# A change to a kernel

A Trainium2 kernel in raw Bass. Each change is traced through the code before it is run; then its result is given, and at the end why.

## The inputs

From the reference program:

~~~python
D_MODEL = 1024
BATCH = 1
SEQ = 2048
DEPTH = 1
EXPAND = 2
D_MIX = EXPAND * D_MODEL
D_CONV = D_MIX // 2
D_GMLP = D_MIX - D_CONV
CONV_GROUPS = 8
CONV_GROUP_DIM = D_CONV // CONV_GROUPS
GMLP_HEADS = 8
GMLP_HEAD_DIM = D_GMLP // GMLP_HEADS
CONV_WIDTH = 31
CONV_HALF = CONV_WIDTH // 2
CHUNK = 128
EPS = 1e-6
D_IN = 3 * D_CONV + 3 * D_GMLP
SPLITS = (D_CONV, 2 * D_CONV, 3 * D_CONV, 3 * D_CONV + D_GMLP, 3 * D_CONV + 2 * D_GMLP)
_first_inputs = first_inputs
_narrow_inputs = first_inputs
D_MIX_2 = D_MODEL
HYENA_WIDTH = D_MIX_2 // 2
POOL_WIDTH = D_MIX_2 - HYENA_WIDTH
HYENA_ORDER = 2
N_DIRECTIONS = 2
SHORT_CONV = 3
FILTER_EMB = 33
FILTER_BANDS = (FILTER_EMB - 1) // 2
FILTER_HIDDEN = 64
FAST_DECAY_PCT = 0.3
SLOW_DECAY_PCT = 1.5
DECAY_TARGET = 1e-2
POOL_WINDOWS = (2, 4, 8, 16)
POOL_GROUP = POOL_WIDTH // len(POOL_WINDOWS)
HYENA_IN = (HYENA_ORDER + 1) * HYENA_WIDTH
PROJ_WIDTH = HYENA_IN + HYENA_WIDTH + 2 * POOL_WIDTH
GRID_W = 64
ATT_HEADS = 8
def setup_inputs(seed=0):
    out = dict(first_inputs(seed))
    for name, value in second_inputs(seed + 1).items():
        if name != "x":
            out[name + "_2"] = value
    for name, value in third_inputs(seed + 2).items():
        if name != "x":
            out[name + "_3"] = value
    return out
def setup_inputs(seed=0):
    import zlib
    import numpy as np
    out = dict(_drawn_inputs(seed))
    spreads = {}
    factors = {'b_out_3': 8.0}
    for name, (base, spread) in spreads.items():
        noise = np.random.default_rng([zlib.crc32(name.encode()), seed]).standard_normal(out[name].shape)
        drawn = base * np.exp(spread * noise) if base else spread * noise
        out[name] = __import__('jax').numpy.asarray(drawn.astype(out[name].dtype))
    for name, factor in factors.items():
        out[name] = (out[name] * factor).astype(out[name].dtype)
    return out
~~~

## The kernel

This version passes the check below. Parts that the changes do not touch are left out, as marked.

~~~python
import math
from contextlib import ExitStack
import numpy as np
import concourse.bass as bass
from concourse import mybir
F32 = mybir.dt.float32
F32R = mybir.dt.float32r
ACT = mybir.ActivationFunctionType
ALU = mybir.AluOpType
AXX = mybir.AxisListType.X
S_LEN = 2048
D = 1024
# ... lines 13 to 20 left out
    def up(self, ev):
        self.n[0] += self.step
        if self.c.counting:
            assert ev not in self.at, ev
            self.at[ev] = self.n[0]
        assert self.at[ev] == self.n[0], ev
        return self.sem, self.step
# ... lines 28 to 34 left out
    def wait_ge(self, sem, value):
        return self
    def then_inc(self, sem, value):
        return self
# ... lines 39 to 45 left out
        self.c, self.banks = c, banks
        self.restart()
        self.bank, self.before = {}, {}
# ... lines 49 to 53 left out
        self.before[key] = self.held.get(b)
        self.held[b] = key
        self.bank[key] = b
# ... lines 57 to 59 left out
def make_context(nc, ctx, A):
# ... lines 61 to 75 left out
    c.zb = ctx.enter_context(nc.sbuf_tensor("zeros", [128, 512], mybir.dt.bfloat16))
    base = (int(nc.sbuf_base) + 31) // 32 * 32
    c.P = [ctx.enter_context(nc.psum_tensor(f"ps{i}", [128, 512], F32)) for i in range(8)]
    c.banks = Banks(c, c.P)
# ... lines 80 to 97 left out
    c.ident = view("ident", take(128), 128)
    c.ones = view("ones", take(128), 128)
# ... lines 100 to 113 left out
    c.by_act, c.by_dve = sig("bank_read_by_act"), sig("bank_read_by_dve")
# ... lines 115 to 124 left out
def take_bank(e, c, key, banks=None):
    banks = banks or c.banks
    p = banks.take(key)
    before = banks.before[key]
# ... lines 129 to 134 left out
class Stream:
# ... lines 136 to 156 left out
    def high(self, e, n):
        c = self.c
        e.wait_ge(*c.w_raw[n % 2][self.blk, n])
        e.activation(self.H[:, n % self.ring, 0:1024], self.raw[:, n % 2, :], ACT.Copy).then_inc(*c.w_hi.up((self.blk, n)))
# ... lines 161 to 173 left out
    def rows(self, e, out, n, i):
# ... lines 175 to 184 left out
def out_half(e, c, p, KT, yh, yl, WO, h, before=None):
# ... lines 186 to 197 left out
def transform_constants():
# ... lines 199 to 217 left out
    wa = np.zeros((128, 2, 128))
    wb = np.zeros((128, 2, 128))
    for e in range(2):
        wa[e::2, e, :] = wk[:64]
        wb[:, e, e::2] = wai
    k["k_wa"] = wa.reshape(128, 256)
# ... lines 224 to 228 left out
    for b in range(32):
        for q in range(2):
            j = 2 * b + q
            re, im = slice(64 * q, 64 * q + 32), slice(64 * q + 32, 64 * q + 64)
            if j:
                th = TWO_PI * ((n2 * (j + 128 * k2)) % 4096) / 4096
                cs, sn = np.cos(th), np.sin(th)
                wx[re, b, 0, q], wx[im, b, 0, q] = cs, sn
                wx[re, b, 1, q], wx[im, b, 1, q] = -sn, cs
                wi[0, q, :, b, q, 0, :], wi[1, q, :, b, q, 0, :] = cs.T, -sn.T
                wi[0, q, :, b, q, 1, :], wi[1, q, :, b, q, 1, :] = sn.T, cs.T
# ... lines 240 to 256 left out
    L = S_LEN
# ... lines 258 to 272 left out
    ec = np.ones((4, 16))
# ... lines 274 to 282 left out
def window_constants():
# ... lines 284 to 294 left out
    reset = np.ones((1, 512), np.float32)
# ... lines 296 to 320 left out
def b1_layout(c):
    L = c.b1 = K()
    R0, R2, view, take = c.R0, c.R2, c.view, c.take
    param_cols(c)
    L.ss, L.rstd = view("b1_ss", take(16), 16), view("b1_rstd", take(16), 16)
    L.ms, L.cs = view("b1_ms", take(16), 16), view("b1_cs", take(8), 8)
    L.rows = [view(f"b1_x{i}", R0 + 16384 + i * 1024, 1024) for i in range(16)]
    L.wa = view("w_ada", R0, 8, 2048)
    L.xt = [view(f"x_t{tb}", o, 8, 512) for tb, o in enumerate((R2 + 10240, R2 + 14336, R0 + 16384, R0 + 24576))]
    L.wg = [view(f"w_gate{q}", R2 + 1024 * q, 8, 128) for q in range(2)]
# ... lines 331 to 333 left out
    L.W = Stream(c, 1, R2, 4, tiles, lambda n: 2 if n > 40 and n % 2 else 1)
    L.srow = view("ada_row", R2 + 8192, 2048)
    L.grow, L.brow = view("gate_row_sb", R2 + 10240, 1024), view("gate_bias", R2 + 11264, 1024)
    L.tmp = view("ht_tmp", R2 + 6144, 4, 512)
    L.junk = view("b1_junk", R2 + 6144, 1024)
    L.praw = view("par_raw", R2 + 8192, 4, 128)
    o = R2 + 10240
    L.AP = [view("conv_in0", o, 2080), view("conv_in1", o + 2080, 2080)]
    L.CV = view("conv_acc", o + 4160, 2048)
    L.sgt = view("b1_sig", o + 6208, 2, 512)
    L.ost = view("b1_ost", o + 7232, 2, 512)
    L.bst = view("v_stats", take(384), 16, 24)
    L.mv, L.rs = view("v_mv", take(32), 16, 2), view("v_rs", take(16), 16)
    L.s2 = view("x1_ss", take(32), 2, 16)
    L.WO = view("wo1", R0, 16, 2048, r=True)
    L.woraw = view("wo1_raw", R2 + 12288, 4, 1024)
    L.LD = view("o1_ld", R2, 4, 1024)
    L.BT, L.wsT = view("sg_bias", R2 + 4096, 8, 128), view("w_s_t", R2 + 5120, 8, 128)
    L.fg, L.gate = view("final_g", R2 + 6144, 1024), view("gate_b", R2 + 7168, 1024)
    p = [R2 + 8192, R2 + 12288]
    L.yh = [view(f"o1_yh{q}", p[q], 2, 1024, r=True) for q in range(2)]
    L.yl = [view(f"o1_yl{q}", p[q] + 2048, 2, 1024, r=True) for q in range(2)]
    L.sq = [view(f"o1_sq{q}", p[q] + 1024, 1024) for q in range(2)]
    L.red = [view(f"o1_red{q}", p[q] + 3072, 256) for q in range(2)]
    L.mu = [view(f"o1_mu{q}", p[q] + 3328, 128) for q in range(2)]
    L.rsd = [view(f"o1_rsd{q}", p[q] + 3456, 128) for q in range(2)]
    L.X, L.CB = view("o1_x", R2 + 16384, 1024), [L.LD[:, 0, :], view("o1_conv", R2 + 17408, 1024)]
    L.T = [view(f"o1_t{q}", p[q], 1024) for q in range(2)] * 8
    L.T[15] = L.CB[1]
    L.sq0 = view("o1_sq_first", p[0] + 2048, 1024)
    L.GR = c.nc.dram_tensor("gate_row", (1024,), F32, kind="Internal").ap()
    L.VR = c.nc.dram_tensor("v_rows", (S_LEN, D), F32, kind="Internal").ap()
    L.slots, n = [], 0
# ... lines 367 to 381 left out
    L.conv, jobs = {}, []
    for at, s in enumerate(L.slots):
        many = {"glu": 4, "a": 4, "gate": 4, "bg": 2, "u": 2, "v": 6, "conv": 62}.get(s[0], 0)
        L.conv[at], jobs = jobs[:many], jobs[many:]
        if s[0] == "conv":
            jobs = [(s[1], h, j) for h in range(2) for j in range(31)]
    L.conv_rest = jobs
    L.ostr, L.sgr, L.sg_user = {}, {}, {}
# ... lines 390 to 397 left out
    L.ost_at = {n: s for s, n in L.ostr.items()}
    sig, dsig = c.sig, c.dsig
    L.par_zero, L.par_ld, L.par_tr = sig("par_zero"), dsig("par_ld"), sig("par_turned")
    L.x_ld = [dsig(f"x_ld{q}") for q in range(4)]
    L.ost_out = [dsig(f"b1_out{q}", L.x_ld[q]) for q in range(2)]
    L.wa_ld = [dsig(f"w_ada_ld{q}") for q in range(2)]
    L.brow_ld = dsig("gate_bias_ld")
    L.stat, L.scaled = sig("b1_row_stats"), sig("b1_rows_scaled")
    L.ada, L.ms_done = sig("ada_done"), sig("ada_shift_scale")
    L.gate_st = dsig("gate_row_st")
    L.pads = sig("conv_pads")
    L.conv_step = sig("conv_step")
    L.cv_out = [dsig(f"conv_out{h}") for h in range(2)]
    L.ws_ld = [dsig(f"w_scale_ld{q}", s) for q, s in enumerate(L.wa_ld + [L.brow_ld, L.gate_st])]
    L.bn = sig("v_stats_done")
    L.wo_ld = [dsig(f"wo_ld{r}") for r in range(4)]
    L.wo_hi, L.wo_lo_dve, L.wo_lo_pool = sig("wo_hi"), sig("wo_lo_dve"), sig("wo_lo_pool")
    c.wo_ld, c.wo_hi, c.wo_lo_dve, c.wo_lo_pool = L.wo_ld, L.wo_hi, L.wo_lo_dve, L.wo_lo_pool
    L.mv_done, L.o_ld, L.c_ld = sig("v_mean_var"), [dsig(f"o1_ld{q}") for q in range(4)], dsig("o1_const_ld")
    L.o_act, L.o_dve, L.o_pool, L.o_pe = sig("o1_act"), sig("o1_dve"), sig("o1_pool"), sig("o1_pe")
    L.x_in = [dsig(f"x_in{q}", s) for q, s in enumerate(L.cv_out + L.o_ld[2:4])]
    L.cv_ld = [L.o_ld[0], dsig("o1_conv_ld", L.brow_ld)]
    L.xin, L.x1_st = dsig("o1_x_ld"), dsig("x1_st")
def b1_sp(e, c):
    L, A = c.b1, c.A
    e.dma_start(c.ident, A["k_ident"]).then_inc(*c.const_ld.up("ident"))
    e.dma_start(c.pair[:, :, :], A["k_pair"]).then_inc(*c.const_ld.up("pair"))
    w_ada = A["w_ada"][0]
    for i in range(16):
        e.dma_start(L.rows[i], A["x"][0][i * 128:(i + 1) * 128, :]).then_inc(*L.x_in[i // 4].up(i))
# ... lines 428 to 436 left out
    for q in range(4):
        if q == 3:
            L.W.load(e, 0)
        e.dma_start(L.wa[:, 2 * q:2 * q + 2, :], w_ada[256 * q:256 * q + 256, 0:2048].rearrange("(k p) n -> p k n", p=128)).then_inc(*L.ws_ld[q].up(q))
# ... lines 441 to 447 left out
    for at, s in enumerate(L.slots):
# ... lines 449 to 456 left out
        if s[0] == "v" and s[2] == 3 and s[3] % 4 == 2:
# ... lines 458 to 464 left out
            if i == 2:
                e.wait_ge(*c.proj[1, 44, ("v", 14)])
                e.wait_ge(*c.w_lo[1, 47])
                e.wait_ge(*L.ada["gate", 7])
# ... lines 469 to 478 left out
def b1_gate_part(e, c, q):
    L = c.b1
# ... lines 481 to 484 left out
    if q >= 2:
        e.wait_ge(*L.ada["gate", q - 2])
    e.dma_start(L.wg[q % 2], c.A["w_ada"][0][:, 2048 + 128 * q:2176 + 128 * q].rearrange("(k p) n -> p k n", p=128)).then_inc(*L.wa_ld[q % 2].up(q))
def b1_wo_load(e, c, k):
    L = c.b1
# ... lines 490 to 495 left out
    L = c.b1
    e.dma_start(L.CB[i % 2].rearrange("p (k t) -> p k t", k=8), by_channels(c.Y[0:8], i)).then_inc(*L.cv_ld[i % 2].up(("conv", i)))
def b1_gate_load(e, c, i):
    L = c.b1
    e.dma_start(L.LD[:, 1, :].rearrange("p (k t) -> p k t", k=8), by_channels(c.GD[0:8], i)).then_inc(*L.o_ld[1].up(i))
def b1_v_load(e, c, i):
    L = c.b1
    e.dma_start(L.LD[:, 2, :], L.VR[i * 128:(i + 1) * 128, :]).then_inc(*L.o_ld[2].up(i))
def b1_u_load(e, c, i):
    L = c.b1
    e.dma_start(L.LD[:, 3, :].rearrange("p (k t) -> p k t", k=8), by_channels(c.Y[8:16], i)).then_inc(*L.o_ld[3].up(i))
def b1_out_sp(e, c):
    L = c.b1
# ... lines 509 to 526 left out
            e.wait_ge(*L.o_pe["out", 14, 1])
            for j in range(1, 4):
                x1_load(e, c, j)
        if i:
            e.wait_ge(*L.x1_st[i - 1])
            e.wait_ge(*L.o_act["x1sq", i - 1])
        else:
            e.wait_ge(*L.o_pe["wsT", 1])
        e.dma_start(L.X, c.A["x"][0][i * 128:(i + 1) * 128, :]).then_inc(*L.xin.up(i))
    x1_load(e, c, 0)
    e.wait_ge(*L.o_pe["out", 15, 1])
    for j in range(4, 8):
        x1_load(e, c, j)
def b1_projected(c):
# ... lines 541 to 581 stand in the diff
        e.activation(c.HH[n // 8][:, n % 8, :], L.tmp[:, n % 4, :], ACT.Copy).then_inc(*c.ht_hi.up((1, n)))
    for s in L.slots:
        if s[0] == "w":
            for n in L.W.todo[s[1]]:
                if n < 2:
                    continue
                if n == 2:
                    e.wait_ge(*c.ht_lo_dve[1, 30])
                    e.wait_ge(*c.ht_lo_pool[1, 31])
                if n == 3:
                    e.wait_ge(*L.ada["rows"])
                L.W.free(e, n, lambda m: (m, 3) if m < 40 else (m - m % 2, ("v", 14)))
                L.W.high(e, n)
        elif s[0] in ("glu", "bg"):
# ... lines 596 to 603 left out
        elif s[0] in ("gate", "v"):
# ... lines 605 to 612 left out
            else:
# ... lines 614 to 616 left out
                e.activation(L.ost[:, r % 2, :], c.banks[s][:, :], ACT.Copy).then_inc(*c.by_act.up(s))
# ... lines 618 to 632 left out
def b1_ost_free(e, c, r):
    L = c.b1
    if r >= 2:
        e.wait_ge(*L.ost_out[r % 2][1, r - 2])
        before = L.ost_at[r - 2]
        if before[0] == "v":
            e.wait_ge(*L.bn[before[2], before[3], 1])
def b1_wo_high(e, c, k):
    L = c.b1
    e.wait_ge(*L.wo_ld[k % 4][1, k])
    e.activation(L.WO[:, k, 0:1024], L.woraw[:, k % 4, :], ACT.Copy).then_inc(*L.wo_hi.up((1, k)))
def b1_first_act(e, c, i):
    L, A = c.b1, c.A
# ... lines 646 to 650 left out
    elif i == 4:
        for g in range(2):
            e.wait_ge(*L.o_pe["wsT", g])
            e.activation(L.wsT[:, 4 * g:4 * g + 4, :].rearrange("p a b -> p (a b)"), c.banks["wsT", g][:, :], ACT.Copy) \
                .then_inc(*c.by_act.up(("wsT", g)))
    elif i == 6:
        b1_squares(e, c, 0)
        e.wait_ge(*L.mv_done[0])
        rsqrt(e, c, L.rs[:, 0:1], L.mv[:, 0, 1:2], 1.0, L.o_act, "rs0")
    elif i == 10:
        b1_norm_act(e, c, 0)
def b1_squares(e, c, i):
    L, q = c.b1, i % 2
# ... lines 664 to 671 left out
    e.activation(L.sq[q] if i else L.sq0, L.CB[q], ACT.Square).then_inc(*L.o_act.up(("sq", i)))
def b1_norm_act(e, c, i):
    L, q = c.b1, i % 2
# ... lines 675 to 684 left out
def b1_out_act(e, c):
    L, A = c.b1, c.A
    for s in b1_projected(c):
        e.wait_ge(*s)
    def high(i):
        q = i % 2
        e.wait_ge(*L.o_pool["u", i])
        e.activation(L.yh[q][:, 1, :], L.LD[:, 3, :], ACT.Copy).then_inc(*L.o_act.up(("h1", i)))
# ... lines 693 to 695 left out
        e.activation(L.yh[q][:, 0, :], L.CB[q], ACT.Copy).then_inc(*L.o_act.up(("h0", i)))
    def result(i):
        s, T = L.s2[:, 0, i:i + 1], L.T[i]
        e.wait_ge(*L.o_pool["x", i])
        e.activation(T, L.X, ACT.Square, accum_out=s).then_inc(*L.o_act.up(("xsq", i)))
        e.wait_ge(*L.o_act["xsq", i])
        rsqrt(e, c, s, s, 1.0 / D, L.o_act, ("s", i))
        e.wait_ge(*L.o_dve["x1", i])
        e.dma_start(c.X1[i * 128:(i + 1) * 128, :], L.X).then_inc(*L.x1_st.up(i))
        e.activation(T, L.X, ACT.Square, accum_out=L.s2[:, 1, i:i + 1]).then_inc(*L.o_act.up(("x1sq", i)))
# ... lines 706 to 712 left out
    rsqrt(e, c, L.rs[:, 1:16], L.mv[:, 1:16, 1:2].rearrange("p a b -> p (a b)"), 1.0, L.o_act, "rs")
    for i in range(16):
# ... lines 715 to 721 left out
        if i == 13:
            rsqrt(e, c, c.rstd2[:, 0:12], L.s2[:, 1, 0:12], 1.0 / D, L.o_act, "rstd2a")
# ... lines 724 to 729 left out
        x1_high(e, c, n)
    result(15)
def b1_dve(e, c):
    L, col = c.b1, c.col
    e.memset(c.ones, 1.0).then_inc(*c.const_ms.up("ones"))
    e.memset(c.eps, EPS).then_inc(*c.const_ms.up("eps"))
    e.memset(c.zb[:, :], 0.0).then_inc(*c.const_ms.up("zb"))
    e.memset(L.praw[:, :, :], 0.0).then_inc(*L.par_zero.up(0))
    def scaled(h):
        e.wait_ge(*L.stat[("rstd", h), 1])
        for i in range(8 * h, 8 * h + 8):
            e.tensor_scalar(L.rows[i], L.rows[i], L.rstd[:, i:i + 1], None, ALU.mult).then_inc(*L.scaled.up(i))
    def turned(tb):
# ... lines 743 to 765 stand in the diff
    def low(n):
        tb, k = n // 8, n % 8
        e.wait_ge(*c.ht_hi[1, n])
        if n == 24:
            e.wait_ge(*c.rows_tr[1, 31])
        e.tensor_tensor(c.HL[tb][:, k, :], L.tmp[:, n % 4, :], c.HH[tb][:, k, :], ALU.subtract) \
            .then_inc(*c.ht_lo_dve.up((1, n)))
    for tb in range(4):
        for k in range(8):
            n = 8 * tb + k
            e.wait_ge(*(c.by_dve if n % 2 else c.by_act)["ht", 1, n])
            if n >= 4:
                e.wait_ge(*(c.ht_lo_pool if n % 2 else c.ht_lo_dve)[1, n - 4])
            e.tensor_scalar(L.tmp[:, n % 4, :], L.xt[tb][:, k, :], L.ms[:, 8 + k:9 + k], L.ms[:, k:k + 1],
# ... lines 780 to 798 left out
    for at, s in enumerate(L.slots):
# ... lines 800 to 815 left out
        elif s[0] == "v":
            kind, n, g, i = s
            r = L.ostr[s]
            if (g == 2 and i) or (g == 3 and i == 0):
# ... lines 820 to 822 left out
                e.wait_ge(*L.ada["gate", q])
                e.tensor_tensor(L.grow[0:1, qs], c.banks["gate", q][0:1, 0:128], L.brow[0:1, qs], ALU.add).then_inc(*c.by_dve.up(("gate", q)))
            e.wait_ge(*c.by_act[s])
            for h in range(2):
                e.bn_stats(L.bst[:, i + h, 6 * g:6 * g + 6], L.ost[:, r % 2, h * 256:(h + 1) * 256]).then_inc(*L.bn.up((g, i, h)))
# ... lines 828 to 836 left out
    L = c.b1
    e.wait_ge(*L.wo_hi[1, k])
    e.tensor_tensor(L.WO[:, k, 1024:2048], L.woraw[:, k % 4, :], L.WO[:, k, 0:1024], ALU.subtract).then_inc(*done.up((1, k)))
def b1_first_dve(e, c, i):
    L = c.b1
    lbc = c.col("sg_ln_b")
    if i == 2:
        e.wait_ge(*L.bn[3, 0, 0])
        e.bn_aggr(L.mv[:, 0, :], L.bst[:, 0, :]).then_inc(*L.mv_done.up(0))
# ... lines 846 to 859 left out
def b1_sums(e, c, i):
    L, q = c.b1, i % 2
# ... lines 862 to 871 left out
    e.wait_ge(*L.o_act["sq", i])
    e.tensor_reduce(L.red[q][:, 128:256], (L.sq[q] if i else L.sq0).rearrange("p (k t) -> p t k", k=8), AXX, ALU.add) \
# ... lines 874 to 877 left out
    e.tensor_scalar(v, v, L.mv[:, i, 0:1], L.rs[:, i:i + 1], ALU.subtract, ALU.mult).then_inc(*L.o_dve.up(("v", i)))
def b1_norm_dve(e, c, i):
    L, q = c.b1, i % 2
# ... lines 881 to 883 left out
    mu, rsd, p = L.mu[q], L.rsd[q], c.banks["st", i]
    e.wait_ge(*L.o_pe["st", i])
    e.tensor_scalar(mu, p[:, 0:128], 1.0 / D, None, ALU.mult).then_inc(*L.o_dve.up(("mu", i)))
    e.wait_ge(*L.o_act["musq", i])
    e.scalar_tensor_tensor(rsd, p[:, 128:256], 1.0 / D, rsd, ALU.mult, ALU.subtract).then_inc(*c.by_dve.up(("st", i)))
    e.wait_ge(*c.by_dve["st", i])
# ... lines 890 to 905 left out
def b1_out_dve(e, c):
    L = c.b1
# ... lines 908 to 926 left out
    for i in range(1, 16):
        e.bn_aggr(L.mv[:, i, :], L.bst[:, i, :]).then_inc(*L.mv_done.up(i))
# ... lines 929 to 949 left out
    L = c.b1
# ... lines 951 to 993 left out
    L = c.b1
    vb, ug = L.LD[:, 2, :], L.LD[:, 3, :]
    e.wait_ge(*c.by_dve["sp", i, 1])
    e.wait_ge(*L.o_ld[3][i])
    e.tensor_tensor(ug, ug, vb, ALU.mult).then_inc(*L.o_pool.up(("u", i)))
def b1_pe(e, c):
    L = c.b1
    e.wait_ge(*c.const_ld["pair"])
    e.wait_ge(*c.const_ms["zb"])
    def params():
        p = take_bank(e, c, "par")
        e.wait_ge(*L.par_ld["cw1"])
        for t in range(4):
            e.transpose(p[:, t * 128:(t + 1) * 128], L.praw[:, t, :], c.ident).then_inc(*L.par_tr.up(t))
    def ada(q):
# ... lines 1009 to 1020 stand in the diff
            if tb >= 2 and c.banks.n % 8 == c.banks.bank["ada"]:
                c.banks.n += 1
            p = take_bank(e, c, ("ht", 1, 8 * tb + k))
# ... lines 1024 to 1031 stand in the diff
    turn(2)
    turn(3)
# ... lines 1034 to 1043 stand in the diff
            e.wait_ge(*(c.ht_lo_pool if k % 2 else c.ht_lo_dve)[1, 8 * tb + k])
            yield k
    for s in L.slots:
        if s[0] in ("glu", "a", "gate", "bg", "u"):
            kind, n, ch, tb = s
            p = take_bank(e, c, s)
            e.wait_ge(*c.w_lo[1, n])
            L.W.cols(e, p, n, tb, pieces(tb) if n == 0 else range(8)).then_inc(*c.proj.up((1, n, tb)))
        elif s[0] == "v":
            kind, n, g, i = s
            p = take_bank(e, c, s)
            e.wait_ge(*c.w_lo[1, n + 1])
            L.W.rows(e, p[:, 0:256], n, i)
            L.W.rows(e, p[:, 256:512], n, i + 1).then_inc(*c.proj.up((1, n, ("v", i))))
# ... lines 1058 to 1083 left out
    L = c.b1
# ... lines 1085 to 1104 left out
def b1_gate_row(e, c, q):
    L = c.b1
    p = take_bank(e, c, ("gate", q))
    e.wait_ge(*L.wa_ld[q % 2][q])
    for k in range(8):
        t = e.matmul(p[0:1, 0:128], L.cs[:, k:k + 1], L.wg[q % 2][:, k, :], start=k == 0, stop=k == 7)
    t.then_inc(*L.ada.up(("gate", q)))
def b1_first_pe(e, c, i):
    L = c.b1
    if i == 4:
        e.wait_ge(*L.c_ld["ws"])
        wsr = L.X.rearrange("p (a b) -> p a b", b=128)
        for g in range(2):
            p = take_bank(e, c, ("wsT", g))
            for j in range(4):
                t = e.transpose(p[:, j * 128:(j + 1) * 128], wsr[:, 4 * g + j, :], c.ident)
            t.then_inc(*L.o_pe.up(("wsT", g)))
    elif i == 6:
        for g in range(2):
            p = take_bank(e, c, ("sum", g))
            e.wait_ge(*c.by_act["wsT", g])
            e.matmul(p[:, :], c.ones, L.wsT[:, 4 * g:4 * g + 4, :], start=True, stop=True).then_inc(*L.o_pe.up(("sum", g)))
    elif i == 8:
        b1_means(e, c, 0)
def b1_means(e, c, i):
    L = c.b1
    p = take_bank(e, c, ("st", i))
    e.wait_ge(*L.o_dve["red", i, 1])
    e.matmul(p[:, 0:256], c.ones, L.red[i % 2], start=True, stop=True).then_inc(*L.o_pe.up(("st", i)))
# ... lines 1134 to 1140 left out
def x1_load(e, c, i):
# ... lines 1142 to 1144 left out
    e.dma_start(c.b2.rows[:, i % 8, :], c.X1[i * 128:(i + 1) * 128, :]).then_inc(*c.row_ld[i % 8].up((2, i)))
def x1_scaled(e, c, i):
    L = c.b2
    e.wait_ge(*c.row_ld[i % 8][2, i])
    e.wait_ge(*c.b1.o_act["rstd2a" if i < 12 else "rstd2", 1])
    e.tensor_scalar(L.rows[:, i % 8, :], L.rows[:, i % 8, :], c.rstd2[:, i:i + 1], None, ALU.mult).then_inc(*L.scaled.up(i))
def x1_turn(e, c, n):
    L, tb, k = c.b2, n // 8, n % 8
    p = take_bank(e, c, ("ht", 2, n))
    for j in range(4):
        if k == 0:
            e.wait_ge(*L.scaled[4 * tb + j])
        t = e.transpose(p[:, j * 128:(j + 1) * 128], L.rows[:, (4 * tb + j) % 8, k * 128:(k + 1) * 128], c.ident)
    t.then_inc(*c.rows_tr.up((2, n)))
def x1_high(e, c, n):
    tb, k, pre = n // 8, n % 8, c.col("pre_norm_g_2")
    e.wait_ge(*c.rows_tr[2, n])
    e.activation(c.HH[tb][:, k, :], c.banks["ht", 2, n][:, :], ACT.Copy, scale=pre[:, k:k + 1]).then_inc(*c.ht_hi.up((2, n)))
# ... lines 1163 to 1167 left out
def b2_layout(c):
    L = c.b2 = K()
# ... lines 1170 to 1173 left out
    L.W = Stream(c, 2, R2, 3, [(w_in, q * 128) for q in cols], lambda n: 1)
    o = R2 + 8192
    L.rows = view("b2_rows", o, 8, 1024)
    L.B = [view(f"b2_b{i}", o + 2064 * i, 2064) for i in range(4)]
    L.ost = view("b2_ost", o + 8256, 4, 512)
    L.ec = view("edge_counts", o + 10304, 4, 16)
    at_pw = c.take(512)
    L.pw = view("pool_w", at_pw, 4, 128)
    L.WF, L.Z, L.H = view("mlp_w", o + 8256, 3, 128), view("mlp_z", o + 8640, 512), view("mlp_h", o + 9152, 512)
    L.V, L.Q, L.fc = view("mlp_v", o + 9664, 512), view("mlp_q", at_pw, 512), view("mlp_fc", o + 10304, 8)
    L.GG = c.nc.dram_tensor("filter_hidden", (128, S_LEN), F32, kind="Internal").ap()
    L.slots = []
# ... lines 1186 to 1212 left out
    L.ostr = {}
# ... lines 1214 to 1217 left out
    L.pw_ld, L.ec_ld = dsig("pool_w_ld", B.wa_ld[0]), dsig("edge_ld", B.wa_ld[1])
    L.scaled = sig("b2_rows_scaled", B.scaled)
    L.pads, L.pool_step, L.taps = sig("b2_pads", B.pads), sig("pool_step"), sig("taps")
    L.mixed, L.turned = sig("pool_mixed", B.par_tr), sig("time_turned")
    L.st_out = dsig("time_out", B.cv_out[0])
    L.zero, L.m_ld, L.z_ld0, L.g_st = sig("mlp_zero"), dsig("mlp_ld"), dsig("mlp_z_ld", B.wa_ld[0]), dsig("hidden_st", B.par_ld)
    L.mlp_pe, L.mlp_dve, L.mlp_act = sig("mlp_pe"), sig("mlp_dve"), sig("mlp_act")
    L.TT, L.ST = L.B[2][:, 0:2048], L.B[3][:, 0:2048]
# ... lines 1226 to 1232 left out
    L.sq, L.pg = view("o2_sq", R0 + 47104, 1024), view("post_g", R0 + 48128, 1024)
    L.X = view("o2_x", R0 + 49152, 2, 1024)
    L.sm = view("o2_sum", c.base, 2, 128)
    L.st = view("o2_st", c.take(16), 2, 8)
# ... lines 1237 to 1307 left out
def b2_act(e, c):
    L, B = c.b2, c.b1
    for s in L.slots:
# ... lines 1311 to 1317 left out
        elif s[0] == "u":
# ... lines 1319 to 1325 left out
            e.activation(L.B[g % 2][:, 8 + tb * 512:8 + (tb + 1) * 512], c.banks[s][:, :], ACT.Copy).then_inc(*c.by_act.up(s))
        elif s[0] in ("zp", "zh"):
# ... lines 1328 to 1336 left out
            if r == 1:
                rsqrt(e, c, c.rstd2[:, 12:16], B.s2[:, 1, 12:16], 1.0 / D, B.o_act, "rstd2")
# ... lines 1339 to 1341 left out
        elif s[0] == "p":
# ... lines 1343 to 1346 left out
            e.activation(L.B[q % 2][:, 1 + tb * 512:1 + (tb + 1) * 512], c.banks[s][:, :], ACT.Copy).then_inc(*c.by_act.up(s))
# ... lines 1348 to 1365 left out
        elif s[0] == "turn":
# ... lines 1367 to 1369 left out
            for jg in range(4):
                e.wait_ge(*L.turned[n, jg] if jg < 3 else L.turned[n])
                e.activation(L.ST[:, 512 * jg:512 * jg + 512], c.banks["turn", n, jg][:, :], ACT.Copy).then_inc(*c.by_act.up(("turn", n, jg)))
            if n == 11:
                hy_big_load(e, c, False)
def b2_dve(e, c):
# ... lines 1376 to 1383 left out
    hi = float(np.float32(6.28125))
    mid = float(np.float32(TWO_PI - 6.28125))
    lo = float(np.float32(TWO_PI - 6.28125 - float(np.float32(TWO_PI - 6.28125))))
    ps = c.col("pool_scale_2")
    cb2, cw2 = c.col("conv_b_2"), c.col("conv_w_2")
    for s in L.slots:
# ... lines 1390 to 1441 left out
        elif s[0] == "taps":
# ... lines 1443 to 1445 left out
            if n:
                e.wait_ge(*L.turned[n - 1])
# ... lines 1448 to 1477 left out
def b2_pe(e, c):
# ... lines 1479 to 1483 left out
    for s in L.slots:
# ... lines 1485 to 1506 left out
        elif s[0] == "turn":
# ... lines 1508 to 1511 left out
            for jg in range(4):
# ... lines 1513 to 1516 left out
                t.then_inc(*L.turned.up((n, jg) if jg < 3 else n))
JOBS = [(0, 0), (0, 1), (1, 0), (1, 1), (0, 2), (0, 3), (1, 2), (1, 3)]
def hy_layout(c):
# ... lines 1520 to 1539 left out
    L.SH = [c.nc.dram_tensor(f"sh{i}", (32, 128, 128), F32, kind="Internal").ap() for i in range(3)]
# ... lines 1541 to 1587 left out
def hy_decay(e, c, i, groups):
    L = c.hy
    cs = slice(JOBS[i][1] * 128, (JOBS[i][1] + 1) * 128)
# ... lines 1591 to 1610 left out
def hy_sp(e, c):
# ... lines 1612 to 1638 left out
    for i in range(8):
# ... lines 1640 to 1662 left out
        rows = L.SH[2].rearrange("b q n -> (b q) n").rearrange("(p m) n -> p m n", m=32)
        for g in range(4):
            e.dma_start(L.T2[:, 8 * g:8 * g + 8, :], rows[:, 8 * g:8 * g + 8, :]).then_inc(*L.b_ld[g].up(i))
# ... lines 1666 to 1676 left out
def hy_act(e, c):
# ... lines 1678 to 1690 left out
    def phase(name, i):
        od, ch = JOBS[i]
        cs = slice(ch * 128, (ch + 1) * 128)
        if name == "kgen":
            ak_free(i, "kgen")
            for g in range(8):
                e.wait_ge(*L.pe["wk", i, g])
                e.activation(flat(L.AK[:, 4 * g:4 * g + 4, :]), c.banks["wk", i, g][:, :], ACT.Copy).then_inc(*c.by_act.up(("wk", i, g)))
            rows = L.SH[0].rearrange("b q n -> (b q) n").rearrange("(p m) n -> p m n", m=32)
# ... lines 1700 to 1702 left out
            for g in range(4):
                e.wait_ge(*c.by_act["wk", i, 2 * g + 1])
                e.dma_start(rows[:, 8 * g:8 * g + 8, :], L.AK[:, 8 * g:8 * g + 8, :]).then_inc(*L.k_st.up((i, g)))
# ... lines 1706 to 1709 left out
        elif name == "da":
            if i:
                e.wait_ge(*L.a_st[i - 1, 3])
            rows = L.SH[1].rearrange("b q n -> (b q) n").rearrange("(p m) n -> p m n", m=32)
            for g in range(8):
                n2 = 4 * g
                e.wait_ge(*L.pe["da", i, g // 4, g % 4])
                e.activation(flat(L.AD[:, n2:n2 + 4, :]), c.banks["da", i, g // 4, g % 4][:, :], ACT.Copy).then_inc(*c.by_act.up(("da", i, g // 4, g % 4)))
                if g % 2:
# ... lines 1719 to 1722 left out
                    e.dma_start(rows[:, n2 - 4:n2 + 4, :], L.AD[:, n2 - 4:n2 + 4, :]).then_inc(*L.a_st.up((i, g // 2)))
            if i == 0:
                hy_decay(e, c, 1, range(8))
        elif name == "kspec":
            for g in range(1, 8, 2):
# ... lines 1728 to 1731 left out
                for h in range(2):
                    hs = slice(64 * h, 64 * h + 64)
                    e.activation(flat(L.KR[hs, ks, :]), p[0:64, :], ACT.Copy).then_inc(*L.kr.up((i, g, "re", h)))
                    done = c.by_act.up(("ks", i, g)) if h else L.kr.up((i, g, "im", h))
                    e.activation(flat(L.KI[hs, ks, :]), p[64:128, :], ACT.Copy, scale=-1.0 if h else 1.0).then_inc(*done)
        elif name == "binv":
            ak_free(i, "binv")
            for g in range(8):
                e.wait_ge(*L.pe["binv", i, g])
                e.activation(flat(L.AK[:, 4 * g:4 * g + 4, :]), c.banks["bi", i, g][:, :], ACT.Copy).then_inc(*c.by_act.up(("bi", i, g)))
# ... lines 1742 to 1817 left out
def hy_filter(e, c, i):
    L = c.hy
    od, ch = JOBS[i]
    cs = slice(ch * 128, (ch + 1) * 128)
# ... lines 1822 to 1829 left out
def hy_pe(e, c):
    L = c.hy
    def phase(name, i):
        od, ch = JOBS[i]
        cs = slice(ch * 128, (ch + 1) * 128)
# ... lines 1835 to 1951 left out
def o2_act(e, c):
    L = c.b2
    for k in range(8):
        e.wait_ge(*L.wo_ld[k][k])
        e.activation(L.WO[k][:, 0:1024], L.woraw[k][:, 1024:2048], ACT.Copy, scale=o2_gain(c, k)).then_inc(*c.wo_hi.up((2, k)))
    def pooled(i, part):
# ... lines 1958 to 1967 left out
        for r in range(2):
# ... lines 1969 to 1971 left out
            e.activation(to[:, hs].rearrange("p (k n) -> p k n", k=2), y, ACT.Copy if part == "hi" else ACT.Square).then_inc(*L.o_act.up((part, i, 1 + r)))
    def gated(i, part):
        if part == "hi":
            e.wait_ge(*c.by_dve["turn2", i])
            e.activation(L.yh[i % 2][:, 0:512], L.yg, ACT.Copy).then_inc(*L.o_act.up(("hi", i, 0)))
        else:
            e.activation(L.sq[:, 0:512], L.yg, ACT.Square).then_inc(*L.o_act.up(("sq", i, 0)))
# ... lines 1979 to 1982 left out
    def roots(i, last):
        st = L.st[:, i % 2, :]
        s0 = L.st[:, (i - 1) % 2, :]
        if last >= 0:
            for h in range(2):
                e.wait_ge(*c.by_dve["out2", last, h])
                e.activation(L.junk, L.T[:, 512 * h:512 * h + 512], ACT.Square, scale=s0[:, 0:1], accum_out=s0[:, 3 + h:4 + h]).then_inc(*L.o_act.up(("ms", last, h)))
                e.wait_ge(*L.o_act["ms", last, h])
        if i < 16:
# ... lines 1992 to 1994 left out
            e.activation(st[:, 0:2], L.sb["sum2", i][:, 0:2], ACT.Ln, scale=1.0 / 512, bias=c.eps).then_inc(*c.by_act.up(("sum2", i)))
        if last >= 0:
            e.wait_ge(*L.o_dve["ms", last])
            e.activation(s0[:, 5:6], s0[:, 5:6], ACT.Ln, scale=1.0 / D, bias=c.eps).then_inc(*L.o_act.up(("ln", last)))
        if i < 16:
            e.wait_ge(*c.by_act["sum2", i])
            e.activation(st[:, 0:2], st[:, 0:2], ACT.Exp, scale=-0.5).then_inc(*L.o_act.up(("rs", i)))
# ... lines 2002 to 2015 left out
def o2_dve(e, c):
    L = c.b2
    def gate(i):
        p = L.tb["turn2", i]
        if i:
            e.wait_ge(*L.o_act["sq", i - 1, 0])
# ... lines 2022 to 2038 left out
    def low_gated(i):
# ... lines 2040 to 2043 left out
        e.wait_ge(*L.o_act["sq", i, 0])
        if i:
            e.wait_ge(*L.o_pe["sum", i - 1])
        e.tensor_reduce(L.sm[:, :, :], L.sq.rearrange("p (g k n) -> p g n k", g=2, k=4), AXX, ALU.add).then_inc(*L.o_dve.up(("sum", i)))
    def both(i, h):
        st, hs = L.st[:, i % 2, :], slice(512 * h, 512 * h + 512)
        if h == 0:
            e.wait_ge(*L.o_act["rs", i])
            e.reciprocal(st[:, 2:3], st[:, 0:1]).then_inc(*L.o_dve.up(("r0", i)))
            e.wait_ge(*L.o_dve["r0", i])
            e.tensor_tensor(st[:, 2:3], st[:, 2:3], st[:, 1:2], ALU.mult).then_inc(*L.o_dve.up(("r1", i)))
# ... lines 2055 to 2061 left out
        e.scalar_tensor_tensor(L.T[:, hs], pp[:, :], st[:, 2:3], L.T[:, hs], ALU.mult, ALU.add).then_inc(*c.by_dve.up(("out2", i, h)))
    def mean_square(i):
        st = L.st[:, i % 2, :]
        e.wait_ge(*L.o_act["ms", i, 1])
        e.tensor_tensor(st[:, 5:6], st[:, 3:4], st[:, 4:5], ALU.add).then_inc(*L.o_dve.up(("ms", i)))
    def finish(i):
        st = L.st[:, i % 2, :]
        e.wait_ge(*L.o_act["root", i])
        e.tensor_tensor(st[:, 6:7], st[:, 5:6], st[:, 0:1], ALU.mult).then_inc(*L.o_dve.up(("s1", i)))
        e.wait_ge(*L.o_dve["s1", i])
        e.wait_ge(*L.pg_ld[0])
        e.scalar_tensor_tensor(L.T, L.T, st[:, 6:7], L.pg, ALU.mult, ALU.mult).then_inc(*L.o_dve.up(("t", i)))
# ... lines 2074 to 2094 left out
def o2_pool(e, c):
    L = c.b2
    for i in range(16):
        X = L.X[:, i % 2, :]
# ... lines 2099 to 2438 left out
def w3_high(e, c, n):
    L, s = c.b3, w3_slot(n)
    e.wait_ge(*L.w_ld[n % 4][n])
    e.activation(L.W[:, s, 0:1024], L.Wraw[:, s, 1024:2048], ACT.Copy).then_inc(*L.hi.up(n))
# ... lines 2443 to 2477 left out
def b3_sp(e, c):
# ... lines 2479 to 2523 left out
    def visit_values(v, g):
        pr, groups, g0, g1 = L.visits[v]
        s, cs = v % 2, slice(pr * 128, (pr + 1) * 128)
# ... lines 2527 to 2681 left out
def b3_act(e, c):
# ... lines 2683 to 2727 left out
    for s in L.order:
# ... lines 2729 to 2731 left out
        elif k == "turn_x":
            i = s[1]
            for g in range(2):
# ... lines 2735 to 2737 left out
                e.activation(L.HH[:, 4 * g:4 * g + 4, 128 * (i % 4):128 * (i % 4) + 128], v3(x2_bank(L, i, g)[:, :], 128), ACT.Copy).then_inc(*L.h_hi.up((i, g)))
# ... lines 2739 to 2751 left out
        elif k == "prod":
# ... lines 2753 to 2756 left out
            e.activation(L.AT[:, n % 2, :], L.ra["prod", n][:, 0:256], ACT.Copy).then_inc(*L.r_act.up((n, "at")))
        elif k == "state":
            n = s[1]
            if L.units[n][2]:
# ... lines 2761 to 2763 left out
                e.activation(L.KVS[:, n % 2, :], L.rb["kv", n][:, 256:512], ACT.Copy).then_inc(*c.by_act.up(("kv", n)))
        elif k == "out":
            n = s[1]
            tb, hd, d, h = L.units[n]
            if d and h:
# ... lines 2769 to 2772 left out
                e.activation(L.O[:, b % 2, :], L.ob["o", b][:, :], ACT.Copy).then_inc(*c.by_act.up(("o", b)))
        elif k == "qk":
            m = s[1]
            x, st = L.E[:, m % 4, 0:128 * len(step_bias(L, m)[1])], L.st[:, m % 4, :]
            e.wait_ge(*L.a_dve["max", m])
            e.activation(x, x, ACT.Exp, bias=st[:, 0:1], accum_out=st[:, 1:2]).then_inc(*L.a_act.up(("exp", m)))
        elif k == "turn":
# ... lines 2780 to 2784 left out
            e.activation(L.PT[:, m % 3, 0:w], L.ab["turn", m][:, 0:w], ACT.Copy).then_inc(*c.by_act.up(("turn", m)))
        elif k == "wo_split":
            for q in range(s[1], s[1] + 4):
                e.wait_ge(*L.wo_ld[q % 4]["wo", q])
                e.activation(L.WO[:, q, 0:1024], L.WOraw[:, q, 1024:2048], ACT.Copy).then_inc(*L.wo_hi.up(q))
        elif k == "sq":
# ... lines 2791 to 2796 left out
            e.activation(L.NF[:, n % 4, :], L.CB[chain_buffer(n)][:, 2, :], ACT.Square).then_inc(*L.fin_a.up((n, "sq")))
# ... lines 2798 to 2804 left out
        elif k == "y_split":
# ... lines 2806 to 2808 left out
            e.activation(L.Y2[b][:, 0:1024], L.Y2raw[b][:, 1024:2048], ACT.Copy).then_inc(*L.o_act.up(("hi", i)))
        elif k == "o_root":
            i = s[1]
            v = L.sto[:, i % 2, 14:15]
            e.wait_ge(*L.o_dve["mv", i])
# ... lines 2814 to 2818 left out
def b3_dve(e, c):
# ... lines 2820 to 2948 left out
    for s in L.order:
# ... lines 2950 to 2988 left out
        elif k == "qk":
# ... lines 2990 to 2992 left out
            x, st = L.E[:, m % 4, 0:128 * len(gs)], L.st[:, m % 4, :]
# ... lines 2994 to 3000 left out
            e.tensor_reduce(st[:, 0:1], x, AXX, ALU.max, negate=True).then_inc(*L.a_dve.up(("max", m)))
        elif k == "div":
            m = s[1]
            x, st = L.E[:, m % 4, 0:128 * len(step_bias(L, m)[1])], L.st[:, m % 4, :]
            e.wait_ge(*L.a_act["exp", m])
            e.reciprocal(st[:, 2:3], st[:, 1:2]).then_inc(*L.a_dve.up(("rec", m)))
            e.wait_ge(*L.a_dve["rec", m])
            e.tensor_scalar(x, x, st[:, 2:3], None, ALU.mult).then_inc(*L.a_dve.up(("div", m)))
# ... lines 3009 to 3050 left out
        elif k == "o_end":
            i = s[1]
            X, st = L.XO[:, i % 3, :], L.sto[:, i % 2, :]
            e.wait_ge(*c.by_dve["out", 3, i, 1])
            for h in range(2):
                e.bn_stats(st[:, 6 * h:6 * h + 6], X[:, h * 512:(h + 1) * 512]).then_inc(*L.o_dve.up(("st", i, h)))
            e.wait_ge(*L.o_dve["st", i, 1])
            e.bn_aggr(st[:, 12:14], st[:, 0:12]).then_inc(*L.o_dve.up(("mv", i)))
# ... lines 3059 to 3061 left out
        elif k == "o_norm":
            i = s[1]
            X, st = L.XO[:, i % 3, :], L.sto[:, i % 2, :]
# ... lines 3065 to 3385 left out
~~~

## The check

Each version is built for the chip and then run in the instruction-level simulator with its race detector on. The run must end, and the outputs must be finite and agree with the reference within bounds. A version can fail by a data race, a semaphore race, a deadlock, NaN or inf, wrong values, a read of memory that it has not written, or a refusal by the build. The simulator fills memory that was never written with NaN and refuses most reads of bytes that still belong to an earlier tile.

## Change 1, to the kernel above

~~~diff
--- before.py
+++ after.py
@@ -541,41 +541,37 @@
     L = c.b1
     return [c.proj[1, 46, ("v", 14)], c.w_lo[1, 47], c.by_act["v", 46, 3, 14], L.bn[3, 14, 1], L.cv_out[0][7], L.cv_out[1][7],
             L.ost_out[0].end(), L.ost_out[1].end(), L.wo_lo_dve[1, 10], L.wo_lo_pool[1, 11]]
+BY_DVE = (1, 3, 5, 9, 13)
 def b1_act(e, c):
     L, A, col = c.b1, c.A, c.col
     e.wait_ge(*c.const_ms["eps"])
-    def squares(a, b):
-        for i in range(a, b):
+    def squares(some):
+        for i in some:
             e.wait_ge(*L.x_in[i // 4][i - i % 4 + 3])
             if i:
-                e.wait_ge(*L.stat["sq", i - 1])
+                e.wait_ge(*L.stat["sq", i - 1 if i - 1 not in BY_DVE else i - 2])
             e.activation(L.junk, L.rows[i], ACT.Square, accum_out=L.ss[:, i:i + 1]).then_inc(*L.stat.up(("sq", i)))
     def factors(h):
         e.wait_ge(*L.stat["sq", 8 * h + 7])
+        e.wait_ge(*c.by_dve["sq", max(i for i in BY_DVE if i // 8 == h)])
         hs = slice(8 * h, 8 * h + 8)
         rsqrt(e, c, L.rstd[:, hs], L.ss[:, hs], 1.0 / D, L.stat, ("rstd", h))
-    def ada_row(n):
-        e.wait_ge(*L.ada["mm"])
-        e.activation(L.srow[0:1, n * 512:(n + 1) * 512], c.banks["ada"][32 * n:32 * n + 1, :], ACT.Copy).then_inc(*L.stat.up(("ada", n)))
     def turned(tb):
         for n in range(8 * tb, 8 * tb + 8, 2):
             e.wait_ge(*c.rows_tr[1, n])
             e.activation(L.xt[tb][:, n % 8, :], c.banks["ht", 1, n][:, :], ACT.Copy).then_inc(*c.by_act.up(("ht", 1, n)))
-    squares(0, 8)
-    factors(0)
-    squares(8, 12)
-    turned(0)
+    for h in range(2):
+        squares(i for i in range(8 * h, 8 * h + 8) if i not in BY_DVE)
+        factors(h)
     e.wait_ge(*c.by_dve["par"])
     e.activation(L.cs, col("c"), ACT.Silu).then_inc(*L.stat.up("cs"))
-    squares(12, 14)
+    turned(0)
     turned(1)
-    squares(14, 16)
-    factors(1)
     turned(2)
     turned(3)
     L.W.high(e, 0)
-    for n in range(2):
-        ada_row(n)
+    e.wait_ge(*L.ada["mm"])
+    e.activation(L.srow[:, 0:256], c.banks["ada"][:, 0:256], ACT.Copy).then_inc(*L.stat.up("ada"))
     L.W.high(e, 1)
     for n in range(32):
         e.wait_ge(*L.ms_done["h", n])
@@ -743,23 +739,36 @@
         for n in range(8 * tb + 1, 8 * tb + 8, 2):
             e.wait_ge(*c.rows_tr[1, n])
             e.tensor_copy(L.xt[tb][:, n % 8, :], c.banks["ht", 1, n][:, :]).then_inc(*c.by_dve.up(("ht", 1, n)))
+    def squares(i):
+        st, mv = L.bst[:, i, 0:12], L.bst[:, i, 12:14]
+        e.wait_ge(*L.x_in[i // 4][i - i % 4 + 3])
+        for h in range(2):
+            e.bn_stats(st[:, 6 * h:6 * h + 6], L.rows[i][:, 512 * h:512 * h + 512]).then_inc(*c.by_dve.up(("bn", i, h)))
+        e.wait_ge(*c.by_dve["bn", i, 1])
+        e.bn_aggr(mv, st).then_inc(*c.by_dve.up(("mv", i)))
+        e.wait_ge(*c.by_dve["mv", i])
+        e.scalar_tensor_tensor(mv[:, 1:2], mv[:, 0:1], mv[:, 0:1], mv[:, 1:2], ALU.mult, ALU.add).then_inc(*c.by_dve.up(("ms", i)))
+        e.wait_ge(*c.by_dve["ms", i])
+        e.tensor_scalar(L.ss[:, i:i + 1], mv[:, 1:2], float(D), None, ALU.mult).then_inc(*c.by_dve.up(("sq", i)))
+    for i in BY_DVE[0:3]:
+        squares(i)
     scaled(0)
-    turned(0)
+    for i in BY_DVE[3:5]:
+        squares(i)
     e.wait_ge(*L.par_tr[3])
     e.tensor_copy(c.pcol[:, :, :].rearrange("p a b -> p (a b)"), c.banks["par"][:, :]).then_inc(*c.by_dve.up("par"))
+    turned(0)
+    scaled(1)
     turned(1)
-    scaled(1)
     turned(2)
     turned(3)
     ba = col("b_ada")
     e.wait_ge(*L.ada["mm"])
-    e.wait_ge(*L.stat["ada", 1])
-    for n in range(2, 4):
-        t = e.tensor_copy(L.srow[0:1, n * 512:(n + 1) * 512], c.banks["ada"][32 * n:32 * n + 1, :])
-    t.then_inc(*c.by_dve.up("ada"))
+    e.tensor_copy(L.srow[:, 256:512], c.banks["ada"][:, 256:512]).then_inc(*c.by_dve.up("ada"))
     e.wait_ge(*L.ada["rows"])
     e.wait_ge(*c.by_dve["par"])
-    e.tensor_tensor(L.ms, c.banks["adac"][:, 0:16], ba[:, 0:16], ALU.add).then_inc(*c.by_dve.up("adac"))
+    e.tensor_tensor(L.ms.rearrange("p (n j) -> p n j", j=4), c.banks["adac"].rearrange("p (j n x) -> p n j x", n=4, x=32)[:, :, :, 0],
+                    ba[:, 0:16].rearrange("p (n j) -> p n j", j=4), ALU.add).then_inc(*c.by_dve.up("adac"))
     e.wait_ge(*c.by_dve["adac"])
     e.scalar_tensor_tensor(L.ms[:, 8:16], L.ms[:, 8:16], 1.0, col("norm_g"), ALU.add, ALU.mult).then_inc(*L.ms_done.up(0))
     e.wait_ge(*L.ms_done[0])
@@ -1009,12 +1018,13 @@
         p = take_bank(e, c, "ada") if q == 0 else c.banks["ada"]
         if q == 0:
             e.wait_ge(*L.stat["cs"])
+            e.matmul(p[:, :], c.zb[:, 0:128], c.zb[:, :], start=True, stop=False)
         e.wait_ge(*L.ws_ld[q][q])
         for k in range(2 * q, 2 * q + 2):
             for n in range(4):
-                t = e.matmul(p[32 * n:32 * n + 1, :], L.cs[:, k:k + 1], L.wa[:, k, n * 512:(n + 1) * 512], start=k == 0, stop=k == 7)
+                e.matmul(p[32 * n:32 * n + 1, :], L.cs[:, k:k + 1], L.wa[:, k, n * 512:(n + 1) * 512], start=False, stop=False)
         if q == 3:
-            t.then_inc(*L.ada.up("mm"))
+            e.matmul(p[:, :], c.zb[:, 0:128], c.zb[:, :], start=False, stop=True).then_inc(*L.ada.up("mm"))
     def turn(tb):
         e.wait_ge(*L.scaled[4 * tb + 3])
         for k in range(8):
@@ -1024,8 +1034,8 @@
             for j in range(4):
                 t = e.transpose(p[:, j * 128:(j + 1) * 128], L.rows[4 * tb + j][:, k * 128:(k + 1) * 128], c.ident)
             t.then_inc(*c.rows_tr.up((1, 8 * tb + k)))
+    params()
     turn(0)
-    params()
     turn(1)
     ada(0)
     ada(1)
@@ -1034,10 +1044,10 @@
     ada(2)
     ada(3)
     pc = take_bank(e, c, "adac")
-    e.wait_ge(*L.stat["ada", 1])
+    e.wait_ge(*L.stat["ada"])
     e.wait_ge(*c.by_dve["ada"])
-    for n in range(16):
-        t = e.matmul(pc[:, n:n + 1], L.srow[0:1, n * 128:(n + 1) * 128], c.ones[0:1, 0:1], start=True, stop=True)
+    for j in range(4):
+        t = e.transpose(pc[:, j * 128:(j + 1) * 128], L.srow[:, j * 128:(j + 1) * 128], c.ident)
     t.then_inc(*L.ada.up("rows"))
     def pieces(tb):
         for k in range(8):
~~~

### Trace

1. Hunks in order.
 - `BY_DVE`, `b1_act`: squares of rows 1, 3, 5, 9, 13 leave ACT; `factors` also waits on `by_dve`; ACT order changes; the two `ada_row` copies become one copy of bank "ada" `[:, 0:256]` into `srow[:, 0:256]`, signalled by `stat["ada"]`.
 - `b1_dve`: new `squares(i)` over `L.bst`, `L.ss`; par copy and `scaled(1)` move; copy of bank "ada" `[:, 256:512]` loses `e.wait_ge(*L.stat["ada", 1])`; `L.ms` reads bank "adac" with strides.
 - `b1_pe`, `ada`: zero matmuls open and close the bank, and real ones use `start=False`.
 - `b1_pe`, order: `params()` precedes `turn(0)`.
 - `b1_pe`, "adac": four transposes replace sixteen matmuls.

2. ACT square chain. For h=0 the rows are 0, 2, 4, 6, 7. Row 2 waits on sq 0, row 4 on sq 2, row 6 on sq 4, row 7 on sq 6. For h=1 the rows are 8, 10, 11, 12, 14, 15; row 8 waits on sq 7, row 10 on 8, row 14 on 12, row 15 on 14. Every key exists, and each wait orders the `L.junk` overwrite. `factors` waits on sq 7 or 15, plus DVE sq 5 or 13. All eight columns of `ss` are therefore covered each time.

3. DVE squares. `L.bst` is 16 by 24, so columns 0:12 and 12:14 fit. Two `bn_stats` of 512 give 12 values. The waits on ("bn", i, 1), ("mv", i) and ("ms", i) separate each dependent pair. The result is mean*mean + variance, times 1024, which is the sum of squares ACT would produce. `scaled(0)` overwrites rows only after `stat[("rstd", 0), 1]`, which follows both engines' squares of rows 0 to 7. That closes for values and for rows.

4. Does the new order form a cycle? DVE: sq 1, 3, 5; `scaled(0)` needs factors(0), which needs sq 5, issued earlier. Then sq 9 and 13, then the par copy, which needs `par_tr[3]`. PE does `params()` first, so beyond the constants awaited at its start it needs only the load and the bank. ACT finishes factors(1) after DVE sq 13 and then waits on "par". DVE `turned(0)` needs PE `turn(0)`, which needs `scaled[3]`, already issued. `scaled(1)` needs factors(1), which waits on no PE work. No cycle appears.

5. Banks. If the counter starts at 0, par takes 0; ht 0 to 7 take 1 to 7 and 0; ht 8 to 15 take the same; ada takes 1. ht 7 reuses par's bank, and the DVE par copy precedes `turned(0)`, so its release is reachable. ada reuses the bank of ht 8, read by ACT. The skip test for tb >= 2 still keeps turns off bank 1. With any other starting number the relative distances are the same.

6. Accumulation. `e.matmul(p[:, :], c.zb[:, 0:128], c.zb[:, :], start=True, stop=False)` writes zeros to all 128 partitions by 512 columns and sets their bits; the Trainium skill's PSUM page says a later matmul without `first_mm` then adds. The 32 matmuls to partitions 0, 32, 64, 96 add K tiles 0 to 7. The closing product adds zero. `zb` was awaited by `e.wait_ge(*c.const_ms["zb"])`. Unused partitions are finite zeros. Nothing else opens a group in that bank during turn(2) and turn(3).

7. `srow` sits at R2+8192, and columns 0:512 are the bytes of `praw`, now on all partitions. Could a write meet a params transpose? ACT passed `c.by_dve["par"]`, which follows `par_tr[3]`; DVE waited on `par_tr[3]` itself. Both writes come after the four reads. `xt[0]` starts at R2+10240, beyond them.

8. "adac" mapping. Transpose j puts `srow[32n, 128j+x]` at `pc[x, 128j+32n]`. That source is element 512n+128j+x, hence chunk 4n+j. The view `"p (j n x) -> p n j x"` with x index 0 picks column 128j+32n, and `L.ms` split `(n j)` picks 4n+j. They match. PE waits on both `L.stat["ada"]` and `c.by_dve["ada"]` before the transposes, so all 512 columns are written. Whether the bank object accepts `.rearrange` without `[:, :]` rests on left-out lines.

9. Reading of bank "ada" by two engines. ACT runs:
 `e.wait_ge(*L.ada["mm"])`
 `e.activation(L.srow[:, 0:256], c.banks["ada"][:, 0:256], ACT.Copy)`.
 DVE runs:
 `e.wait_ge(*L.ada["mm"])`
 `e.tensor_copy(L.srow[:, 256:512], c.banks["ada"][:, 256:512])`.
 Are they ordered by anything else? ACT before its copy has `turned(3)` and `L.W.high(e, 0)`, which waits on `w_raw`; neither waits on by_dve "ada". DVE before its copy has `turned(3)`, with no wait on `stat["ada"]`. The previous code had DVE wait on `L.stat["ada", 1]`, which put the DVE reads after ACT's. That wait is gone, and no other replaces it; both engines are released by the same increment.

10. Does reading disjoint columns help? Both copies cover partitions 0 to 127, thus all four quadrants of one 2 KiB bank. The Trainium skill's PSUM page states that ScalarE-read with VectorE-read on one bank and quadrant raises `PSUM_COLLISION`, disjoint columns included, and that guarding must be by bank and quadrant. So this is a real bank conflict, although no byte is shared.

11. Later reuse of the bank: PE waited for both copies before its next work, so a writer cannot meet a slow ACT read. The destination halves of `srow` do not overlap either. The only unordered pair is the two reads of step 9.

12. Weighing. Values, counters, accumulation and deadlock close. The unordered ACT and DVE reads of one PSUM bank are left on every schedule, since no semaphore orders them. The forecast is a PSUM bank conflict reported as a race, with the residual doubt that the detector may not count two reads as one.

Verdict before the run: it fails with a data race (chance of passing: 23 in 100).

### Result

The version failed with a data race.

~~~text
PsumBankConflict: PSUM bank conflict (core 0): Activation READ(ps1) and the earlier DVE READ(ps1) both use PSUM bank 1, partitions 0-31, and nothing orders them: the earlier instruction is DVE instruction #63 and engine Activation is only synchronized with DVE instructions through #58.
Prior Instruction I-34033 : DVE TensorCopy wait:S[ada_done]>=1 out=[dt.float32@ada_row_91_set+256:[[2048, 128], [1, 256]]] in=[dt.float32@ps1_set+256:[[512, 128], [1, 256]]]  update:S[bank_read_by_dve]++1
Current Instruction I-27760 : ACT Activation wait:S[ada_done]>=1 out=[dt.float32@ada_row_91_set:[[2048, 128], [1, 256]]] in=[dt.float32@ps1_set:[[512, 128], [1, 256]], 0, 1, 0] func=ActivationFunctionType.Copy  update:S[b1_row_stats]++1
~~~

## Trying a fix

Step 9 found this. The pair is ACT's read of `ps1` columns 0:256 and DVE instruction #63, the `+256` read; ACT is synchronized with DVE only through #58. Restoring DVE's wait, now on `L.stat["ada"]`, also keeps `by_dve["ada"]` as the last release.

~~~diff
--- before.py
+++ after.py
@@ -765,4 +765,5 @@
     ba = col("b_ada")
     e.wait_ge(*L.ada["mm"])
+    e.wait_ge(*L.stat["ada"])
     e.tensor_copy(L.srow[:, 256:512], c.banks["ada"][:, 256:512]).then_inc(*c.by_dve.up("ada"))
     e.wait_ge(*L.ada["rows"])
~~~

The DVE read now starts after the ACT read has completed, so the two reads of the bank are ordered. ACT needs only `turned(3)`, `L.W.high(e, 0)` and `L.ada["mm"]` first, none of which needs the DVE copy, so no cycle is expected. No count or byte changes. What remains is a fault that the stopped run hid, in the strided read of "adac" or the reuse of `L.bst`; both look sound. Chance of passing: 88 in 100.

The patched version passed the check.

The run confirms that ordering the two reads satisfies the check and that no hidden fault followed; the patched version was not run on a chip. The patch cures the fault and keeps the split copy, giving up only the overlap of its halves. The forecast's "ACT needs only" is too narrow: ACT also waits earlier on `c.by_dve["par"]` and the DVE squares, which DVE issues before its copy, so no cycle follows.

## Why change 1 failed

The deciding rule is on the Trainium skill's PSUM page: two engines must be kept apart by bank and 32-partition quadrant, reads against reads and disjoint columns included.

The starting kernel had two protections: DVE's wait on ACT's copies, and reads in different quadrants, ACT on partitions 0 and 32 and DVE on 64 and 96. The change gave up both. By the same page, a chip whose two copies overlap would raise `PSUM_COLLISION` and mostly return wrong data.

The trace in hindsight. The forecast before the first run was right. Step 9 decided it by finding both copies behind `L.ada["mm"]` with nothing else between them, and step 10 supplied the bank and quadrant rule. The result settles the doubt in step 12: the detector does count two reads. Step 8 left open whether `c.banks["adac"].rearrange` is accepted; the patched version keeps that line and passed, so it is. Step 5 rests partly on left-out lines of `take_bank` and `Banks`; its bank 1 for "ada" agrees with the message. No second fault showed.

To carry over. When a change lets two of TensorE, ScalarE and VectorE read or write one PSUM bank, or widens such accesses over more partitions, check that a semaphore orders the two engines or that their 32-partition quadrants differ; disjoint columns do not separate them, and two reads count as well.
